# A change to a kernel

A Trainium2 kernel in raw Bass. Each change is traced through the code before it is run; then its result is given, and at the end why.

## The inputs

From the reference program:

~~~python
D_MODEL = 1024
BATCH = 1
SEQ = 256
DEPTH = 2
MEM_TOKENS = 256
HEAD_DIM = 64
MIX_WIDTH = D_MODEL
MEM_HEADS = 4
MEM_WIDTH = MEM_HEADS * HEAD_DIM
MAIN_WIDTH = MIX_WIDTH - MEM_WIDTH
S5_GROUP_DIM = 16
S5_GROUPS = MAIN_WIDTH // S5_GROUP_DIM
S5_STATE = 64
S5_DT_MIN = 0.001
S5_DT_MAX = 0.1
MOBA_HEADS = MAIN_WIDTH // HEAD_DIM
MOBA_KV_HEADS = 4
MOBA_GROUP = MOBA_HEADS // MOBA_KV_HEADS
KV_WIDTH = MOBA_KV_HEADS * HEAD_DIM
MOBA_BLOCK = 256
MOBA_TOP_BLOCKS = 3
MOBA_Q_CHUNK = 16
D_FF_DENSE = 256 * ((8 * D_MODEL // 3 + 255) // 256)
N_EXPERTS = 8
TOP_K = 2
D_FF_EXPERT = 7 * D_MODEL // 2
N_A_LAYERS = DEPTH // 2
RMS_EPS = 1e-6
NEG_INF = -1e30
kernel_name = "yoco_s5_moba_mem_moe_trunk"
~~~

The reference program's inputs, by name, type and shape:

~~~text
x: float32 [1, 256, 1024]
mem: float32 [1, 256, 1024]
l0_mix_norm: float32 [1024]
l0_w_in: float32 [1024, 1024]
l0_s5_lam_re: float32 [48, 64]
l0_s5_lam_im: float32 [48, 64]
l0_s5_log_dt: float32 [48]
l0_s5_b_re: float32 [48, 64, 16]
l0_s5_b_im: float32 [48, 64, 16]
l0_s5_c_re: float32 [48, 16, 64]
l0_s5_c_im: float32 [48, 16, 64]
l0_s5_d: float32 [768]
l0_s5_w_glu: float32 [768, 768]
l0_s5_b_glu: float32 [768]
l0_mem_norm: float32 [1024]
l0_w_mem_k: float32 [1024, 256]
l0_w_mem_v: float32 [1024, 256]
l0_mem_q_gain: float32 [64]
l0_mem_k_gain: float32 [64]
l0_w_out: float32 [1024, 1024]
l0_ffn_norm: float32 [1024]
l0_ffn_w_gate: float32 [1024, 2816]
l0_ffn_w_up: float32 [1024, 2816]
l0_ffn_w_down: float32 [2816, 1024]
kv_norm: float32 [1024]
kv_w_k: float32 [1024, 256]
kv_w_v: float32 [1024, 256]
kv_k_gain: float32 [64]
l1_mix_norm: float32 [1024]
l1_w_in: float32 [1024, 1024]
l1_moba_q_gain: float32 [64]
l1_mem_norm: float32 [1024]
l1_w_mem_k: float32 [1024, 256]
l1_w_mem_v: float32 [1024, 256]
l1_mem_q_gain: float32 [64]
l1_mem_k_gain: float32 [64]
l1_w_out: float32 [1024, 1024]
l1_ffn_norm: float32 [1024]
l1_moe_router: float32 [1024, 8]
l1_moe_w_gate: float32 [8, 1024, 3584]
l1_moe_w_up: float32 [8, 1024, 3584]
l1_moe_w_down: float32 [8, 3584, 1024]
~~~

## The kernel

This version passes the check below. Parts that the changes do not touch are left out, as marked.

~~~python
import math
import numpy as np
import concourse.bass as bass
from concourse import mybir
from contextlib import ExitStack
P = 128
T = 256
TM = T // P
D = 1024
KT = D // P
HD = 64
GROUPS, GDIM, NSTATE = 48, 16, 64
# ... lines 13 to 15 left out
CHUNKS = T // STEPS
# ... lines 17 to 31 left out
def trunk(nc, w, out):
    fp, f32r, i32 = mybir.dt.float32, mybir.dt.float32r, mybir.dt.int32
    ALU, ACT, AX = mybir.AluOpType, mybir.ActivationFunctionType, mybir.AxisListType
    ctx = ExitStack()
    with ctx:
        ctx.enter_context(nc.allow_non_contiguous_dma(reason="short head gain vectors"))
        sems = {}
        def S(name):
            if name not in sems:
                sems[name] = ctx.enter_context(nc.semaphore(name))
            return sems[name]
        BASE, RING_END, END = -(-nc.sbuf_base // 64) * 64, NSLOT * SLOT, 53200
        ring = nc.alloc_sbuf_tensor_at("ring", [P, RING_END], fp, offset=BASE)
        work = nc.alloc_sbuf_tensor_at("work", [P, END - RING_END], fp, offset=BASE + 4 * RING_END)
        PS = [ctx.enter_context(nc.psum_tensor(f"bank{b}", [P, 512], fp)) for b in range(8)]
# ... lines 47 to 70 left out
        CT = at(CT0, KT, T)
# ... lines 72 to 99 left out
        KX = 24576
# ... lines 101 to 104 left out
        VX = at(CT0, 2, PAIRS, CHUNKS)
# ... lines 106 to 139 left out
        PB0, PT0, QT0 = at(HS0, 4, 2 * T), at(A0, 4, 2 * T), at(KX, 4, T, rows=HD)
# ... lines 141 to 143 left out
        HTHL = hi_lo("ht_hl", HT0, 2, KT, T)
        CTH0 = hi_lo("ct_hi", B0, KT, T)
        HTLO1 = hi_lo("ht_lo", A0, KT, T)
        CTL0 = hi_lo("ct_lo", B0 + 2048, KT, T)
# ... lines 148 to 181 left out
        def q_scale(tag, h):
            return hrs[:, 16:24].rearrange("p (m h) -> p m h", m=TM)[:, :, h] if tag == "m0" else \
# ... lines 184 to 188 left out
        M0_HEADS = [(h, QT0[:, h], kT0[:, h], vM[0][:, :, h * HD:(h + 1) * HD], 6 + h // 2) for h in range(4)]
        A1_HEADS = [(h, QT1[half(h), h // 2], kTkv[half(h), h // 3], VKV[:, :, (h // 3) * HD:(h // 3 + 1) * HD], h // 2)
# ... lines 191 to 214 left out
        stream += [("kv", kv_pair("kv_w_k", "kv_w_v")),
# ... lines 216 to 218 left out
                   ("wout1b", cols("l1_w_out", 512, 512)), ("wout1b_hi", [])]
# ... lines 220 to 241 left out
        uses, units = [0] * 8, {}
# ... lines 243 to 258 left out
        def unit(pe, key, b, turn=None):
            n = uses[b]
            uses[b] += 1
            units[key] = (b, n)
# ... lines 263 to 266 left out
            return PS[b]
        def ready(ins, key):
            ins.then_inc(bank_full[units[key][0]], 1)
        def got(eng, key, turn=None):
            b, n = units[key]
            eng.wait_ge(bank_full[b], n + 1 if turn is None else turn.value(n + 1, PER[b]))
            return PS[b]
        def free(ins, key):
            ins.then_inc(bank_free[units[key][0]], 1)
        def read_out(eng, key, turn=None):
            b, n = units[key]
            eng.wait_ge(bank_free[b], n + 1 if turn is None else turn.value(n + 1, PER[b]))
# ... lines 279 to 329 left out
        def _(pe):
# ... lines 331 to 344 left out
            def wide(name, tag, h, ms, banks, xs, stage, ahead=None, done=None):
# ... lines 346 to 359 left out
                item_done[name] = item_done[name + "_hi"] = units[(tag, h, ms[-1])]
            def transpose(o, i, rows=P):
                return nc.tensor.transpose(o, i, ident[0:rows, 0:rows])
            def idle_products(b, n):
                pe.wait_ge(bank_free[b], uses[b])
                for _ in range(n):
                    mm(PS[b][:, 0:P], lhsT=ident, rhs=ident, start=True, stop=True)
# ... lines 367 to 386 left out
            def proj_half(name, src, tag, h, banks, cols=None, between=None):
# ... lines 388 to 398 left out
                item_done[name] = units[(tag, h, TM - 1)]
# ... lines 400 to 402 left out
            idle_products(5, 12)
# ... lines 404 to 419 left out
            def proj_kv(name, src, tag, banks, ahead=None):
# ... lines 421 to 431 left out
                item_done[name] = units[(tag, TM - 1)]
# ... lines 433 to 503 left out
            def attention(tag, heads, masked, pbuf, pt_sb, banks):
                LB, PB = banks
                ng = len(heads) // 2
                def logits(n):
# ... lines 508 to 514 left out
                    for m in range(TM):
                        for a in range(2):
                            _, q, k, _, _ = heads[2 * n + a]
# ... lines 518 to 534 left out
                def outs(n):
                    for a in range(2):
                        read_out(pe, (tag, "PT", n, a))
                    p = unit(pe, (tag, "O", n), PB[(2 * n + 1) % len(PB)])
                    for kt_ in range(TM):
                        for a in range(2):
                            m0 = P if kt_ and masked(2 * n + a) else 0
                            last = mm(p[64 * a:64 * a + 64, m0:T], lhsT=heads[2 * n + a][3][:, kt_],
                                      rhs=pt_sb[:, (n % 2) * 2 + a, kt_ * T:(kt_ + 1) * T - m0],
                                      start=(kt_ == 0), stop=(kt_ == TM - 1), skip_group_check=True)
                    ready(last, (tag, "O", n))
                return logits, flip, outs, ng
            lg, fl, ou, ng = attention("m0", M0_HEADS, lambda h: False, PB0, PT0, ((0, 1, 2, 3), (6, 7)))
# ... lines 548 to 575 left out
            idle_products(3, 3)
# ... lines 577 to 580 left out
            for n in range(6):
# ... lines 582 to 584 left out
                    last = mm(p[:, 0:T], lhsT=s[:, k * wn + n0:k * wn + n0 + P], rhs=GT6[:, k], start=(k == 0), stop=(k == 5))
                ready(last, ("glu", n))
                if n == 0:
                    for m in range(TM):
                        read_out(pe, ("q0T", m))
                        read_out(pe, ("mkT", 0, m))
                if n < 2:
                    lg(n)
                if n == 3 or n == 5:
                    item_done["glua" if n == 3 else "glub"] = units[("glu", n)]
            fl(0)
            def state_space_and_memory(k):
                if k == 3:
                    ou(0)
                    fl(1)
                if k == 6:
                    ou(1)
# ... lines 602 to 608 stand in the diff
                    read_out(pe, parts[m])
                    for k in (2 * q, 2 * q + 1):
                        last = transpose(p[:, (k % 2) * T + m * P:(k % 2) * T + (m + 1) * P], XS[:, m, k * P:(k + 1) * P])
                ready(last, ("T" + tag, q))
            wide("wout0a", "wout0", 0, (0, 1), (0, 1), (CTH0, CTL0), "wout0", state_space_and_memory)
            mem_keys(1, (6, 7))
            wide("wout0b", "wout0", 1, (0,), (4,), (CTH0, CTL0), "wout0")
            for q in range(2):
                flip_cols("f0", q, 6 + q, [("wout0", 0, m) for m in range(TM)])
            wide("wout0b", "wout0", 1, (1,), (5,), (CTH0, CTL0), "wout0")
            st[0] += len(f_last)
            for n, (kind, c, j) in enumerate(fparts):
                nf = FCH[c] // P
                if kind == "g" and j == 0:
                    hp = [unit(pe, ("h", c, f), 4 * (c > 0) + f) for f in range(nf)]
                if kind == "d" and j == 0:
                    pe.wait_ge(S("hid_lo"), c + 1)
# ... lines 626 to 648 left out
                else:
                    h, kpp = "gu".index(kind), PART // FCH[c]
                    for kk_ in range(kpp):
# ... lines 652 to 654 left out
                        for f in range(nf):
                            o = kk_ * FCH[c] + f * P
                            last = three(hp[f][:, h * T:(h + 1) * T], [w_[:, o:o + P] for w_ in hl],
                                         [HTHL[:, x, k] for x in range(2)], h == 0 and k == 0, k == KT - 1,
# ... lines 659 to 665 left out
            proj_kv("kv", CT, "kv", (0, 1), lambda k: pe.wait_ge(S("ct_kv_act" if k < 4 else "ct_kv_dve"), k % 4 // 2 + 1))
            for q in range(4):
                read_out(pe, ("Tkv", q))
            for m in range(TM):
                wide("win1a", "win1", 0, (m,), (4 + m,), (HTHL[:, 0], HTLO1), "win1")
# ... lines 671 to 677 left out
            def win1b(m, ahead=None):
                wide("win1b", "win1", 1, (m,), (m,), (HTHL[:, 0], HTLO1), "win1", ahead)
# ... lines 680 to 693 left out
                    ready(last, ("q1T", 2 * h + b))
            lg, fl, ou, ng = attention("a1", A1_HEADS, lambda h: h < 12, PB1, PT1, ((4, 5, 6, 7), (2, 3)))
            win1b(0, keys_and_queries)
            pe.wait_ge(S("kT_halves"), 2)
            pe.wait_ge(S("mask_b"), 2)
            for b in range(2):
                read_out(pe, ("q1T", b))
            lg(0)
            lg(1)
            win1b(1)
            for m in range(TM):
                read_out(pe, ("mkT", 1, m))
            w1 = weight_halves("wout1a")
            acc1 = []
            def out_block(k):
                if k == 0:
                    item("wout1a")
# ... lines 711 to 717 stand in the diff
                    if k == KT - 1:
                        ready(last, ("wout1", 0, m))
            for n in range(ng):
                fl(n)
                if n == 2:
                    for b in range(2, 4):
                        read_out(pe, ("q1T", b))
                if n + 2 < ng:
                    lg(n + 2)
                if n == 0:
                    q_pairs(1, (0, 1))
                if n + 2 >= ng:
                    out_block(n - 2)
                ou(n)
                if 2 <= n and n + 2 < ng:
                    out_block(n - 2)
            for k in range(ng - 2, KT):
                out_block(k)
            item_done["wout1a"] = item_done["wout1a_hi"] = units[("wout1", 0, TM - 1)]
            wide("wout1b", "wout1", 1, (0,), (6,), (HTHL[:, 0], HTHL[:, 1]), "wout1b", None, 0)
            for q in range(2):
                flip_cols("f1", q, 2 + q, [("wout1", 0, m) for m in range(TM)])
            wide("wout1b", "wout1", 1, (1,), (7,), (HTHL[:, 0], HTHL[:, 1]), "wout1b", None, 0)
            idle_products(6, 3)
            for q in range(2, 4):
                flip_cols("f1", q, 2 + q, [("wout1", 1, m) for m in range(TM)])
            idle_products(6, 5)
            pe.wait_ge(S("ld_router"), 16)
            p = unit(pe, "router", 0)
            for q in range(4):
                read_out(pe, ("Tf1", q))
                for m in range(TM):
                    for k in (2 * q, 2 * q + 1):
# ... lines 751 to 757 stand in the diff
            for col, terms in ((0, ((TRIB, 0),)), (1, ((ONESB, 0), (TRIB, 1))), (2, ((ONESB, 0), (ONESB, 1)))):
                for q, (mat, m) in enumerate(terms):
                    last = mm(p[:, col * NE:(col + 1) * NE], lhsT=mat[:, :], rhs=SELB[:, m * NE:(m + 1) * NE],
                              start=(q == 0), stop=(q == len(terms) - 1), skip_group_check=True)
            ready(last, "place")
            y_base = [0, 0]
            def gather(turn, key):
                for b in range(2):
                    p = unit(pe, (key, "xg", b), 7 - b, turn)
                    for kk_ in range(4):
                        k = 4 * b + kk_
                        for m in range(TM):
                            last = mm(p[:, kk_ * CAP:(kk_ + 1) * CAP], lhsT=HS[:, m, k * P:(k + 1) * P],
                                      rhs=PICK[:, m], start=(kk_ == 0 and m == 0), stop=(m == TM - 1),
                                      skip_group_check=True)
                    ready(last, (key, "xg", b))
# ... lines 774 to 782 left out
            def expert(turn, key):
# ... lines 784 to 793 left out
                for n in range(NPT):
# ... lines 795 to 811 left out
                    else:
# ... lines 813 to 815 left out
                        for a in range(4):
# ... lines 817 to 819 left out
                            if n == FLIP0 and a == 1:
                                flip(0)
                                p = PS[units[(key, "gu", c, 0)][0]]
                        if j == 1:
                            ready(last, (key, "gu", c, "gu".index(kind)))
                    if n not in ends_bank:
                        last.then_inc(S("part_used"), 1)
                    if n in SC_AT:
                        scatter(turn, key, turn, *SC_AT[n])
                    if n in FLIP_AT and n != FLIP0:
                        flip(FLIP_AT[n])
                    if n == GT_AT:
                        pe.wait_ge(S("pgate"), turn.count("pgate", 1))
                        p2 = unit(pe, (key, "gt"), 7, turn)
                        for m in range(TM):
                            transpose(p2[0:CAP, m * P:(m + 1) * P], PICK[:, m])
                        for m in range(TM):
                            last = mm(p2[0:CAP, T:T + 1], lhsT=PICK[:, m], rhs=GWC[:, m], start=(m == 0), stop=(m == TM - 1),
                                      skip_group_check=True)
                        ready(last, (key, "gt"))
# ... lines 840 to 846 stand in the diff
            idle_products(5, 4)
            def passes(key, first, end):
                base = list(uses)
                y_base[:] = uses[4:6]
                with pe.Fori(first, end) as i:
                    expert(Turn(i, first), key)
                for b in range(8):
                    assert uses[b] - base[b] == PER[b], (b, uses[b] - base[b])
                    uses[b] = base[b] + PER[b] * (end - first)
                for n, m in SC_AT.values():
                    scatter(Turn(end, first), (key, "end"), None, n, m)
            pe.wait_ge(S("flag"), 1)
            over = pe.value_load(flag[0:1, 0:1], min_val=0, max_val=1)
            passes("main", 0, NE)
            with pe.If(over > 0):
                pe.wait_ge(S("gate_zero"), 1)
                passes("over", NE, PASSES * NE)
# ... lines 864 to 872 left out
        def _(sp):
# ... lines 874 to 877 left out
            def load_static(n):
                for dst, src in stream[n][1]:
                    sp.dma_start(dst(at(slot_of(n) * SLOT, SLOT)), src).then_inc(full[slot_of(n)], 16)
            for m in range(TM):
                sp.dma_start(XS[:, m], w["x"][0, m * P:(m + 1) * P, :]).then_inc(S(f"ld_x{m}"), 16)
            def load(dst, src, sem):
                sp.dma_start(dst, src).then_inc(S(sem), 16)
            for n in range(NA):
# ... lines 886 to 891 left out
                else:
                    if n >= 6:
                        got(sp, ("m0", "L", 1, 1) if s == NSLOT - 1 else ("yT", 2))
# ... lines 895 to 965 left out
        def _(pool):
            g = nc.gpsimd
            n_chain = [0]
            def link(ins):
                n_chain[0] += 1
                ins.then_inc(S("pool_chain"), 1)
                pool.wait_ge(S("pool_chain"), n_chain[0])
# ... lines 973 to 978 left out
            def root(tag, n, src, dst, width):
                pool.wait_ge(S("ss_" + tag), n)
                link(g.tensor_scalar(src, src, 1.0 / width, EPS, ALU.mult, ALU.add))
                g.tensor_tensor(dst, src, mh[:, 0:src.shape[-1]], ALU.pow).then_inc(S("rs_" + tag), 1)
# ... lines 983 to 988 left out
            def complex_sums(dst, tag, n0, ops):
                for n in range(PAIRS // 2):
                    pool.wait_ge(S("prods"), 4 * (n0 + n + 1))
                    b = (n0 + n) % 2
                    for ri in range(2):
                        last = g.tensor_tensor(dst[:, ri, 2 * n:2 * n + 2], prod[:, b, 2 * ri].rearrange("p (j c) -> p j c", j=2),
                                               prod[:, b, 2 * ri + 1].rearrange("p (j c) -> p j c", j=2), ops[ri])
                        if ri:
                            last.then_inc(S("s5_" + tag), 1)
            complex_sums(Wt, "w", 0, (ALU.subtract, ALU.add))
            pool.wait_ge(S("s5_w"), 12)
            for ri in range(2):
                for g2 in range(2):
                    g.tensor_copy(W0bd[g2 * 64:(g2 + 1) * 64, ri, :, g2 * GDIM:(g2 + 1) * GDIM],
                                  Wt[g2 * 64:(g2 + 1) * 64, ri, :, 7 * GDIM:8 * GDIM]).then_inc(S("s5_w0"), 1)
                    pool.wait_ge(S("s5_w0"), 2 * ri + g2 + 1)
            complex_sums(CA, "ca", 12, (ALU.add, ALU.subtract))
            got(pool, ("Bm", 11))
            g.memset(Tm[:, 1], 0.0).then_inc(S("tm_zero"), 1)
            root("mk0", 1, hss[:, 0:8], hrs[:, 0:8], HD)
            root("q0", 1, hss[:, 16:24], hrs[:, 16:24], HD)
            root("mk1", 1, hss[:, 8:16], hrs[:, 8:16], HD)
            for n in range(6):
# ... lines 1012 to 1023 stand in the diff
            got(pool, ("ffn", 3))
            link(g.memset(TRI, 1.0))
            g.memset(ONES, 1.0).then_inc(S("tri"), 1)
            link(g.memset(MSK, 0.0))
            g.affine_select(out=TRI, in_=TRI, compare_op=ALU.is_gt, fill=0.0, base=0,
                            pattern=[[1, P]], channel_multiplier=-1).then_inc(S("tri"), 1)
            g.affine_select(out=MSK, in_=MSK, compare_op=ALU.is_ge, fill=NEG, base=0,
                            pattern=[[-1, P]], channel_multiplier=1).then_inc(S("tri"), 1)
            pool.wait_ge(S("tri"), 3)
            g.tensor_copy(IDB[:, :], ident).then_inc(S("mask_b"), 1)
            g.tensor_copy(MSKB[:, :], MSK).then_inc(S("mask_b"), 1)
            g.tensor_copy(TRIB[:, :], TRI).then_inc(S("tri_b"), 1)
            g.tensor_copy(ONESB[:, :], ONES).then_inc(S("tri_b"), 1)
# ... lines 1037 to 1044 stand in the diff
            ac = nc.scalar.activation
            def load(dst, src, sem):
                act.dma_start(dst, src).then_inc(S(sem), 16)
            load(lam_r.rearrange("j (g p) -> j g p", g=2), w["l0_s5_lam_re"].rearrange("(g j) p -> j g p", g=2), "ld_lam")
            load(lam_i.rearrange("j (g p) -> j g p", g=2), w["l0_s5_lam_im"].rearrange("(g j) p -> j g p", g=2), "ld_lam")
            load(ldt, w["l0_s5_log_dt"].rearrange("(g j) -> j g", g=2), "ld_lam")
            for r, name in ((G_MIX0, "l0_mix_norm"), (G_MEM0, "l0_mem_norm"), (G_FFN0, "l0_ffn_norm"), (G_KV, "kv_norm"),
                            (G_MIX1, "l1_mix_norm"), (G_MEM1, "l1_mem_norm"), (G_FFN1, "l1_ffn_norm")):
                load(grow[r:r + 8, :], w[name].rearrange("(r p) -> r p", p=P), "ld_gains")
            load(grow[G_BGLU:G_BGLU + 6, :], w["l0_s5_b_glu"].rearrange("(r p) -> r p", p=P), "ld_gains")
            def square(src, tag, col, ld=None):
                for m in range(TM):
                    if ld:
                        act.wait_ge(S(f"{ld}{m}"), 16)
                    ac((at(12288, TM, D) if src is MEMR else HS)[:, m], src[:, m], ACT.Square,
                       accum_out=ss[:, col + m:col + m + 1]).then_inc(S("ss_" + tag), 1)
            def scale_rows(src, tag, col, done):
                act.wait_ge(S("rs_" + tag), 1)
                for m in range(TM):
                    ac(HS[:, m], src[:, m], ACT.Copy, scale=rs[:, col + m:col + m + 1]).then_inc(S(done), 1)
# ... lines 1065 to 1074 left out
            free(ac(gT, p[:, 0:G_ROWS], ACT.Copy), "gT")
            read_out(act, "gT")
            def gains_out(key, q, outs):
                p = got(act, (key, q))
                for dst, row in outs:
                    for a in range(2):
                        k = 2 * q + a
                        last = ac(dst[:, k], p[:, a * T:(a + 1) * T], ACT.Copy, scale=gT[:, row + k:row + k + 1])
# ... lines 1083 to 1086 left out
            def kv_out(tag, col, rows, vals):
                for m in range(TM):
                    p = got(act, (tag, m))
                    ac(rows(m), p[:, 0:256], ACT.Copy, scale=rs[:, col + m:col + m + 1])
                    free(ac(vals(m), p[:, 256:512], ACT.Copy, scale=rs[:, col + m:col + m + 1]), (tag, m))
            act.wait_ge(S("rs_mem"), 1)
            act.wait_ge(S("rs_x0"), 1)
            def win0_out(h):
                for m in range(TM):
                    p = got(act, ("win0", h, m))
                    free(ac(HS[:, m, h * 512:(h + 1) * 512], p[:, :], ACT.Copy, scale=rs[:, 2 + m:3 + m]), ("win0", h, m))
# ... lines 1098 to 1101 left out
            for ri in range(2):
                p = got(act, ("cT", ri))
                free(ac(cT[:, ri], p[:, 0:PAIRS * GDIM], ACT.Copy, scale=1.0 if ri == 0 else -1.0), ("cT", ri))
            for s in range(0, STEPS, 2):
                act.wait_ge(S(f"u_step{s}"), 32)
                ac(U5[:, :, s * GDIM:(s + 1) * GDIM], U4[:, s].rearrange("p (g i) -> p g i", i=GDIM), ACT.Copy).then_inc(S("u5_act"), 1)
            kv_out("mkv0", 0, lambda m: mkrow(0, m), lambda m: vM[0][:, m])
            def clear(x, n):
                return ac(x.rearrange("p (a b) -> p a b", b=P), ident.unsqueeze(1).to_broadcast([P, n // P, P]), ACT.Copy, scale=0.0)
            for n in range(12):
                if n % 4 == 0:
                    p = got(act, ("Ug", n // 4))
                    free(ac(Ug[:, n * 4:n * 4 + 16].rearrange("p a (r b) -> p a r b", r=SL),
                            p[:, :].rearrange("p (a b r) -> p a r b", a=16, r=SL), ACT.Copy), ("Ug", n // 4))
                p = got(act, ("Bm", n))
                ri, jq = n // 6, n % 6
                free(ac(Bm[:, ri, jq * 4:jq * 4 + 4], p[:, :].rearrange("p (a c) -> p a c", a=4), ACT.Copy), ("Bm", n))
            act.wait_ge(S("s5_w0"), 4)
            clear(Tm[:, 0], STEPS * PAIRS * GDIM).then_inc(S("tm_zero"), 1)
            for n in range(3):
                p = got(act, ("V", n))
                dst, src = (VX[:, n, 0:16], p[:, :].rearrange("p (j c) -> p j c", c=CHUNKS)) if n < 2 else \
                    (VX[:, :, 16:24], p[:, :].rearrange("p (r j c) -> p r j c", r=2, c=CHUNKS))
                free(ac(dst, src, ACT.Copy), ("V", n))
# ... lines 1126 to 1128 left out
            for n in range(2):
                p = got(act, ("K", n))
                nq = (4, 2)[n]
                for a in range(4):
                    j0 = 16 * n + a
                    last = ac(Kst[:, :, j0:j0 + 4 * nq - 3:4],
                              p[32 * a:32 * a + 32, 0:nq * P].rearrange("p (q k o) -> p k q o", q=nq, k=STEPS), ACT.Copy)
                free(last, ("K", n))
            def mem_keys_out(l):
                for m in range(TM):
                    got(act, ("mkT", l, m))
                for m in range(TM):
                    p = got(act, ("mkT", l, m))
                    if l:
                        cp = ac(kT1[:, :, m * P:(m + 1) * P], p[:, 0:2 * P].rearrange("p (h t) -> p h t", h=2), ACT.Copy,
                                scale=gp[:, 1:2])
                    else:
                        cp = ac(kT0[:, :, m * P:(m + 1) * P], p[0:HD, :].rearrange("p (h t) -> p h t", h=4), ACT.Copy,
                                scale=gp[0:HD, 0:1])
                    free(cp, ("mkT", l, m))
            for m in range(TM):
                p = got(act, ("q0T", m))
                free(ac(QT0[:, :, m * P:(m + 1) * P], p[0:HD, :].rearrange("p (h t) -> p h t", h=4), ACT.Copy), ("q0T", m))
            clear_carried(1)
            toeplitz(act, 1)
            act.wait_ge(S("scan"), 1)
            act.wait_ge(S("xbd_zero"), 2)
            for g2 in range(2):
# ... lines 1157 to 1162 stand in the diff
                hi_, _, x = weight_part(name, c * PART, PART)
                ac(hi_, x, ACT.Copy).then_inc(S(stage + "_hi"), 1)
            def softmax(tag, n, pbuf, masked, heads):
                for a in range(2):
                    act.wait_ge(S(tag + "_max"), 2 * n + a + 1)
                    p = PS_OF(tag, n, a)
                    for m in range(TM):
                        nk = P * (m + 1) if masked(2 * n + a) else T
                        c = 2 * a + m
                        last = ac(pbuf[:, (n % 2) * 2 + a, m * T:m * T + nk], p[:, m * T:m * T + nk], ACT.Exp,
                                  bias=snm[:, n % 2, c:c + 1], scale=q_scale(tag, heads[2 * n + a][0])[:, m:m + 1], accum_out=ssum[:, n % 2, c:c + 1])
                    free(last, (tag, "L", n, a))
            def PS_OF(tag, n, a):
                return PS[units[(tag, "L", n, a)][0]]
            def pt_out(tag, n, pt, masked):
                for a in range(2):
                    p = got(act, (tag, "PT", n, a))
                    d = pt[:, (n % 2) * 2 + a]
                    nk = T + P if masked(2 * n + a) else 2 * T
                    free(ac(d[:, 0:nk], p[:, 0:nk], ACT.Copy), (tag, "PT", n, a))
            kv_out("mkv1", 0, lambda m: mkrow(1, m), lambda m: vM[1][:, m])
            for n in range(3):
                p = got(act, ("Y", n))
                ac(Ysb[:, :, n * P + 64:(n + 1) * P].rearrange("p k (a o) -> p k a o", a=4),
                   p[64:128, :].rearrange("p (a k o) -> p k a o", a=4, k=STEPS), ACT.Copy).then_inc(S("y_act"), 1)
            for n in range(3):
                p = got(act, ("yT", n))
                for g2 in range(2):
                    last = ac(GT6[:, g2 * 3 + n].rearrange("p (b r k) -> p b r k", r=SL, k=STEPS),
                              p[:, :].rearrange("p (k g r b) -> p g b r k", k=STEPS, g=2, r=SL)[:, g2], ACT.Gelu_apprx_tanh)
                free(last, ("yT", n))
            act.wait_ge(S("gp"), 3)
            mem_keys_out(0)
            for n in range(6):
                if n == 2:
                    for i in range(2):
                        softmax("m0", i, PB0, lambda h: False, M0_HEADS)
                if n >= 2:
                    act.wait_ge(S("ct0"), n - 1)
                p = got(act, ("glu", n))
                free(ac(SIG[:, n % 2], p[:, 0:T], ACT.Sigmoid, bias=gT[:, G_BGLU + n:G_BGLU + n + 1]), ("glu", n))
# ... lines 1204 to 1212 stand in the diff
                    gains_out("T" + tag, q, outs)
            def norm(tag, col, parts, rows=True):
                for key in parts:
                    read_out(act, key)
                square(XS, tag, col)
                if tag == "f0":
                    mem_keys_out(1)
                if rows:
                    scale_rows(XS, tag, col, "rows_" + tag)
            def f_hi(n):
                kind, c, j = fparts[n]
                it = NAMES.index(f"{kind}{c}")
                if j == 0:
                    act.wait_ge(full[slot_of(it)], need[it])
                if n >= NFP:
                    f_free(act, n - NFP)
                ac(FPART[:, n % NFP, 0], at(slot_of(it) * SLOT + j * PART, PART), ACT.Copy).then_inc(S("f_hi"), 1)
            act.wait_ge(S("ct0"), 6)
            for n in range(2):
                got(act, ("m0", "O", n))
# ... lines 1233 to 1235 left out
            for q in range(4):
                p = got(act, ("Tf0", q))
                for a in range(2):
                    k = 2 * q + a
                    last = ac(HTHL[:, 0, k], p[:, a * T:(a + 1) * T], ACT.Copy, scale=gT[:, G_FFN0 + k:G_FFN0 + k + 1])
# ... lines 1241 to 1247 left out
            for n in range(NFP, len(fparts) + NFP):
# ... lines 1249 to 1256 left out
                if n - NFP in f_bank and fparts[n - NFP][0] == "u":
# ... lines 1258 to 1261 left out
                    ac(HIDHL[:, c % 2, 0, 0:nf], HID0[:, 0:nf], ACT.Copy).then_inc(S("hid_hi"), 1)
            for q in range(2):
                p = got(act, ("Tkv", q))
                for a in range(2):
                    last = ac(CT[:, 2 * q + a], p[:, a * T:(a + 1) * T], ACT.Copy, scale=gT[:, G_KV + 2 * q + a:G_KV + 2 * q + a + 1])
                last.then_inc(S("ct_kv_act"), 1)
            norm("kv", 2, [("ffn", b) for b in range(4)], rows=False)
            for q in range(4):
# ... lines 1270 to 1272 left out
                for a in range(2):
                    k = 2 * q + a
                    last = ac(HTHL[:, 0, k], p[:, a * T:(a + 1) * T], ACT.Copy, scale=gT[:, G_MIX1 + k:G_MIX1 + k + 1])
                last.then_inc(S("ht1_hi"), 1)
            for c in range(4):
                weights_hi("win1a", "win1", c)
            for c in range(4):
                weights_hi("win1b", "win1", c)
            act.wait_ge(S("rs_kv"), 1)
            kv_out("kv", 2, lambda m: KVR[:, m], lambda m: VKV[:, m])
            for c in range(4):
                weights_hi("wout1a", "wout1", c)
            def win1_out(h, m):
                p = got(act, ("win1", h, m))
                free(ac(HS[:, m, h * 512:(h + 1) * 512], p[:, :], ACT.Copy, scale=rs[:, 2 + m:3 + m]), ("win1", h, m))
            def q_pairs_out(b):
                p = got(act, ("q1T", b))
# ... lines 1290 to 1314 stand in the diff
                    act.wait_ge(full[e_slot(q)], q_turn.weights(e_need(q)))
                ac(w_hi(n), at(e_slot(q) * SLOT + j * HALF, HALF), ACT.Copy).then_inc(S("hi"), 1)
            got(act, ("a1", "O", ng - 1))
            for n in range(3):
                hi(n, Turn(0, 0))
            for q in range(2):
                gains_out("Tf1", q, [(HTF, G_FFN1)])
            for m in range(TM):
                read_out(act, ("wout1", 1, m))
                ac(HS[:, m], XS[:, m], ACT.Square, accum_out=ss[:, m:m + 1]).then_inc(S("ss_f1"), 1)
            scale_rows(XS, "f1", 0, "rows_f1")
            act.wait_ge(S("rt_d"), 1)
            ac(EX, LG, ACT.Exp).then_inc(S("rt_e"), 1)
            def xg_out(turn, key):
                for b in range(2):
                    p = got(act, (key, "xg", b), turn)
                    for a in range(4):
                        k = 4 * b + a
                        last = ac(XG[:, 0, k], p[:, a * CAP:(a + 1) * CAP], ACT.Copy, scale=gT[:, G_FFN1 + k:G_FFN1 + k + 1])
                    last.then_inc(S("hi_small"), 1)
            def expert(turn, key):
                later = Turn(turn.i + 1, turn.start)
                for n in range(FIRST, NPT + FIRST):
# ... lines 1338 to 1345 left out
                    if k in FLIP_AT:
                        p = got(act, (key, "aT", FLIP_AT[k]), turn)
                        ac(AT[FLIP_AT[k] % 2][:, 0].rearrange("p f t -> p (f t)"), p[:, 0:4 * CAP], ACT.Copy).then_inc(S("hi_small"), 1)
                    if k == GT_AT:
                        p = got(act, (key, "gt"), turn)
                        ac(PICKTR[0:CAP], p[0:CAP, 0:T], ACT.Copy)
                        free(ac(GC[0:CAP], p[0:CAP, T:T + 1], ACT.Copy), (key, "gt"))
# ... lines 1353 to 1355 left out
                for b in range(2):
                    p = got(act, (key, "y", b), turn)
                    ac(YRHL[0:CAP, 0, b * 512:(b + 1) * 512], p[0:CAP, :], ACT.Copy,
# ... lines 1359 to 1373 left out
        def _(dve):
            v = nc.vector
            n_chain = [0]
            def link(ins):
                n_chain[0] += 1
                ins.then_inc(S("dve_chain"), 1)
                dve.wait_ge(S("dve_chain"), n_chain[0])
                return ins
            tt, tsc = v.tensor_tensor, v.tensor_scalar
            def zeros(x, n):
                z = ident.unsqueeze(1).to_broadcast([P, n // P, P])
                return tt(x.rearrange("p (a b) -> p a b", b=P), z, z, ALU.subtract)
# ... lines 1386 to 1424 left out
            link(tt(t1, t1, t2, ALU.subtract))
            link(tt(fi, t1, zi, ALU.mult))
            def cmul(dr, di, ar, ai_, br, bi, n):
# ... lines 1428 to 1431 left out
                link(tt(dr, w0, w1, ALU.subtract))
# ... lines 1433 to 1512 left out
            def carry(w_, b0, nb, src, dst):
# ... lines 1514 to 1518 left out
                d_ = dst.rearrange("p (o j) b -> p o j b", o=2)
# ... lines 1520 to 1543 left out
            def maxima(tag, n, masked, heads):
                for a in range(2):
# ... lines 1546 to 1551 left out
                    else:
                        last = v.tensor_reduce(out=snm[:, n % 2, c:c + 2], in_=p[:, :].rearrange("p (m k) -> p m k", m=2),
                                               axis=AX.X, op=ALU.max, negate=True)
                    link(last)
                    q = q_scale(tag, heads[2 * n + a][0])
                    tt(snm[:, n % 2, c:c + 2], snm[:, n % 2, c:c + 2], q, ALU.mult).then_inc(S(tag + "_max"), 1)
            def normalise(tag, n, pbuf, masked):
                for a in range(2):
                    read_out(dve, (tag, "L", n, a))
                    link(v.reciprocal(srec[:, n % 2, 2 * a:2 * a + 2], ssum[:, n % 2, 2 * a:2 * a + 2]))
                    for m in range(TM):
                        nk = P * (m + 1) if masked(2 * n + a) else T
                        x = pbuf[:, (n % 2) * 2 + a, m * T:m * T + nk]
                        last = tsc(x, x, srec[:, n % 2, 2 * a + m:2 * a + m + 1], None, ALU.mult)
                    last.then_inc(S(tag + "_p"), 1)
            def weights_lo(name, stage, h, c):
# ... lines 1568 to 1576 stand in the diff
                free(v.tensor_copy(Ysb[:, :, n * P:n * P + 64].rearrange("p k (a o) -> p k a o", a=4),
                                   p[0:64, :].rearrange("p (a k o) -> p k a o", a=4, k=STEPS)), ("Y", n))
                if n == 0:
                    dve.wait_ge(S("rs_mk0"), 1)
                    r = heads_of(MKR[0].rearrange("p a b -> p (a b)"))
                    tt(r, r, hrs[:, 0:8].unsqueeze(2).to_broadcast([P, 8, HD]), ALU.mult).then_inc(S("mk0_rows"), 1)
            for m in range(TM):
                read_out(dve, ("mkv1", m))
            dve.wait_ge(S("ss_q0"), 1)
            head_norm([(heads_of(MKR[1].rearrange("p a b -> p (a b)")), 8)], 8, "mk1", 8, sq0, "mk1_rows")
            for n in range(6):
                if n == 2:
                    dve.wait_ge(S("rs_q0"), 1)
                    maxima("m0", 0, no, M0_HEADS)
                    maxima("m0", 1, no, M0_HEADS)
                    normalise("m0", 0, PB0, no)
                    normalise("m0", 1, PB0, no)
                read_out(dve, ("glu", n))
                tt(CT[:, n], SIG[:, n % 2], GT6[:, n], ALU.mult).then_inc(S("ct0"), 1)
# ... lines 1596 to 1604 stand in the diff
                    p = got(dve, key)
                    x = XS[:, m, h * 512:(h + 1) * 512]
                    free(tt(x, x, p[:, :], ALU.add), key)
            def cols_out(tag, outs):
                for q in (0, 2):
                    p = got(dve, ("T" + tag, q))
                    for dst, row in outs:
                        for a in range(2):
                            k = 2 * q + a
                            last = tsc(dst[:, k], p[:, a * T:(a + 1) * T], gT[:, row + k:row + k + 1], None, ALU.mult)
                    free(last, ("T" + tag, q))
            def f_lo(n):
                kind, c, j = fparts[n]
                it = NAMES.index(f"{kind}{c}")
                dve.wait_ge(S("f_hi"), n + 1)
                tt(FPART[:, n % NFP, 1], at(slot_of(it) * SLOT + j * PART, PART), FPART[:, n % NFP, 0].bitcast(fp),
                   ALU.subtract).then_inc(S("f_lo"), 1)
# ... lines 1622 to 1624 left out
            for q in range(4):
# ... lines 1626 to 1628 left out
                p = PS[units[("Tf0", q)][0]]
                for a in range(2):
                    k = 2 * q + a
                    last = v.scalar_tensor_tensor(HTHL[:, 1, k], p[:, a * T:(a + 1) * T], gT[:, G_FFN0 + k:G_FFN0 + k + 1],
                                                  HTHL[:, 0, k].bitcast(fp), ALU.mult, ALU.subtract)
                free(last, ("Tf0", q))
            n_sg = 0
            for n in range(NFP, len(fparts) + NFP):
# ... lines 1637 to 1647 left out
                if n - NFP + 1 in f_bank and n - NFP + 1 < len(fparts) and fparts[n - NFP + 1][0] == "u":
# ... lines 1649 to 1655 left out
                    for f in range(FCH[c] // P):
# ... lines 1657 to 1660 left out
                        free(tt(HID0[:, f], SG0[:, f], PS[units[("h", c, f)][0]][:, T:2 * T], ALU.mult), ("h", c, f))
                if n - NFP in f_bank and fparts[n - NFP][0] == "u":
# ... lines 1663 to 1665 left out
                    tt(HIDHL[:, c % 2, 1, 0:nf], HID0[:, 0:nf], HIDHL[:, c % 2, 0, 0:nf].bitcast(fp),
                       ALU.subtract).then_inc(S("hid_lo"), 1)
# ... lines 1668 to 1672 left out
            for q in (2, 3):
                p = got(dve, ("Tkv", q))
                for a in range(2):
                    last = tsc(CT[:, 2 * q + a], p[:, a * T:(a + 1) * T], gT[:, G_KV + 2 * q + a:G_KV + 2 * q + a + 1], None, ALU.mult)
                last.then_inc(S("ct_kv_dve"), 1)
            for q in range(4):
                dve.wait_ge(S("ht1_hi"), q + 1)
                p = PS[units[("Tkv", q)][0]]
                for a in range(2):
                    k = 2 * q + a
                    last = v.scalar_tensor_tensor(HTLO1[:, k], p[:, a * T:(a + 1) * T], gT[:, G_MIX1 + k:G_MIX1 + k + 1],
                                                  HTHL[:, 0, k].bitcast(fp), ALU.mult, ALU.subtract)
# ... lines 1685 to 1708 left out
            read_out(dve, "kvT")
            for i in range(2):
                v.tensor_copy(kTkv[half(1 - i), i:4:2], kTkv[half(i), i:4:2]).then_inc(S("kT_halves"), 1)
            q_pairs_out(0)
            q_squares(1, 0, "q1b")
            ca = lambda h: h < 12
            dve.wait_ge(S("rs_q1a"), 1)
            ng = len(A1_HEADS) // 2
            for n in range(2):
                maxima("a1", n, ca, A1_HEADS)
            for n in range(2):
                normalise("a1", n, PB1, ca)
            q_squares(1, 1, "q1b")
            for n in range(ng):
                if n == 2:
                    dve.wait_ge(S("rs_q1b"), 1)
                if n + 2 < ng:
# ... lines 1726 to 1732 stand in the diff
                    for c in range(2 * (n + 2 - ng), 2 * (n + 2 - ng) + 2):
                        weights_lo("wout1b", "wout1b", 0, c)
            link(v.memset(LOWER, 0.0))
            for e in range(1, NE):
                last = v.memset(LOWER[:, e, 0:e], 1.0)
            link(last)
            def lo(turn, n):
                q, j = n // 2, n % 2
                dve.wait_ge(S("hi"), turn.count("hi", n + 1))
                tt(LO[e_slot(q)][:, j * HALF:(j + 1) * HALF], at(e_slot(q) * SLOT + j * HALF, HALF), w_hi(n).bitcast(fp),
                   ALU.subtract).then_inc(S("lo"), 1)
            residual([(0, m, ("wout1", 0, m)) for m in range(TM)])
            lo(Turn(0, 0), 0)
            lo(Turn(0, 0), 1)
            residual([(1, 0, ("wout1", 1, 0))])
            lo(Turn(0, 0), 2)
            residual([(1, 1, ("wout1", 1, 1))])
# ... lines 1750 to 1773 left out
            tt(LG, LG, vt[:, 0:2].unsqueeze(2).to_broadcast([P, TM, NE]), ALU.subtract).then_inc(S("rt_d"), 1)
# ... lines 1775 to 1779 left out
            def xg_out(turn, key):
                for b in range(2):
                    dve.wait_ge(S("hi_small"), b + 1 if turn is None else turn.count("hi_small", NC_E + b + 1))
                    p = PS[7 - b]
                    for a in range(4):
                        k = 4 * b + a
                        last = v.scalar_tensor_tensor(XG[:, 1, k], p[:, a * CAP:(a + 1) * CAP], gT[:, G_FFN1 + k:G_FFN1 + k + 1],
                                                      XG[:, 0, k].bitcast(fp), ALU.mult, ALU.subtract)
# ... lines 1788 to 1792 left out
            def expert(turn, key):
                later = Turn(turn.i + 1, turn.start)
                for n in range(FIRST, NPT + FIRST):
# ... lines 1796 to 1804 left out
                    if k in FLIP_AT:
                        dve.wait_ge(S("hi_small"), turn.count("hi_small", FLIP_AT[k] + 1))
                        a_hl = AT[FLIP_AT[k] % 2]
                        free(tt(a_hl[:, 1].rearrange("p f t -> p (f t)"), PS[6][:, 0:4 * CAP],
                                a_hl[:, 0].rearrange("p f t -> p (f t)").bitcast(fp), ALU.subtract), (key, "aT", FLIP_AT[k]))
# ... lines 1810 to 1818 left out
                for b in range(2):
                    dve.wait_ge(S("yr_hi"), turn.count("yr_hi", b + 1))
                    free(v.scalar_tensor_tensor(YRHL[0:CAP, 1, b * 512:(b + 1) * 512], PS[4 + b][0:CAP, :], GC[0:CAP],
                                                YRHL[0:CAP, 0, b * 512:(b + 1) * 512].bitcast(fp),
                                                ALU.mult, ALU.subtract), (key, "y", b))
# ... lines 1824 to 1878 left out
~~~

## The check

Each version is built for the chip and then run in the instruction-level simulator with its race detector on. The run must end, and the outputs must be finite and agree with the reference within bounds. A version can fail by a data race, a semaphore race, a deadlock, NaN or inf, wrong values, a read of memory that it has not written, or a refusal by the build. The simulator fills memory that was never written with NaN and refuses most reads of bytes that still belong to an earlier tile.

## Change 1, to the kernel above

~~~diff
--- before.py
+++ after.py
@@ -602,7 +602,7 @@
                 if k < 6:
                     pe.wait_ge(S("ct0_lo"), k + 1)
                 else:
-                    pe.wait_ge(S("m0_ct"), k - 5)
+                    read_out(pe, ("m0", "O", k - 6))
             def flip_cols(tag, q, b, parts):
                 p = unit(pe, ("T" + tag, q), b)
                 for m in range(TM):
@@ -711,7 +711,7 @@
                     acc1.extend(unit(pe, ("wout1", 0, m), m) for m in range(TM))
                 if k % 2 == 0:
                     pe.wait_ge(S("wout1_lo"), k // 2 + 1)
-                pe.wait_ge(S("a1_ct"), k + 1)
+                read_out(pe, ("a1", "O", k))
                 for m in range(TM):
                     last = three(acc1[m][:, :], [HTHL[:, x, k, m * P:(m + 1) * P] for x in range(2)],
                                  [w_[:, k * 512:(k + 1) * 512] for w_ in w1], k == 0, k == KT - 1)
@@ -751,7 +751,7 @@
                         last = mm(p[:, m * NE:(m + 1) * NE], lhsT=HTF[:, k, m * P:(m + 1) * P], rhs=ROUT[:, k],
                                   start=(k == 0 and m == 0), stop=(k == KT - 1), skip_group_check=True)
             ready(last, "router")
-            idle_products(6, 8)
+            idle_products(6, 5)
             pe.wait_ge(S("sel"), 1)
             pe.wait_ge(S("tri_b"), 2)
             p = unit(pe, "place", 1)
@@ -840,7 +840,7 @@
                     if n == XG_AT:
                         pe.wait_ge(S("pick"), turn.count("pick", 1))
                         gather(turn, key)
-            idle_products(7, 7)
+            idle_products(7, 3)
             pe.wait_ge(S("pick"), 1)
             pe.wait_ge(S("rows_f1"), TM)
             gather(None, "first")
@@ -1012,12 +1012,7 @@
                 pool.wait_ge(S("ct0"), n + 1)
                 link(g.tensor_copy(CTH0[:, n], CT[:, n]))
                 g.tensor_tensor(CTL0[:, n], CT[:, n], CTH0[:, n].bitcast(fp), ALU.subtract).then_inc(S("ct0_lo"), 1)
-            def o_halves(tag, n, dst, k, low):
-                read_out(pool, (tag, "O", n))
-                link(g.tensor_copy(dst[:, k], CT[:, k]))
-                g.tensor_tensor(low[:, k], CT[:, k], dst[:, k].bitcast(fp), ALU.subtract).then_inc(S(tag + "_ct"), 1)
-            for n in range(2):
-                o_halves("m0", n, CTH0, 6 + n, CTL0)
+            got(pool, ("m0", "O", 1))
             g.memset(ONESF, 1.0).then_inc(S("ones_f"), 1)
             root("f0", 2, ss[:, 0:2], rs[:, 0:2], D)
             root("kv", 2, ss[:, 2:4], rs[:, 2:4], D)
@@ -1037,8 +1032,6 @@
             root("kvh", 1, hss[:, 0:8], hrs[:, 0:8], HD)
             root("q1a", 2, hss[:, 8:24], hrs[:, 8:24], HD)
             root("q1b", 2, hss[:, 24:40], hrs[:, 24:40], HD)
-            for n in range(8):
-                o_halves("a1", n, HTHL[:, 0], n, HTHL[:, 1])
             root("f1", 2, ss[:, 0:2], rs[:, 0:2], D)
         @block.scalar
         def _(act):
@@ -1157,6 +1150,9 @@
                 g_ = slice(g2 * 64, (g2 + 1) * 64)
                 ac(Xbd[g_, 1, :, g2 * 32 + SB:g2 * 32 + CHUNKS], VX[g_, 1, :, 0:CHUNKS - SB], ACT.Copy).then_inc(S("xbd"), 1)
                 ac(Xbd[g_, 1, :, g2 * 32 + 1:g2 * 32 + SB], VX[g_, 1, :, CHUNKS - SB:CHUNKS - 1], ACT.Copy).then_inc(S("xbd"), 2)
+            def o_hi(tag, n, dst, heads):
+                p = got(act, (tag, "O", n))
+                ac(dst[:, heads[2 * n][4]], p[:, 0:T], ACT.Copy).then_inc(S(tag + "_o_hi"), 1)
             def weights_hi(name, stage, c):
                 if c == 0:
                     weights_there(act, name)
@@ -1204,9 +1200,12 @@
                 if n in (3, 4):
                     for c in range(2 * (n - 3), 2 * (n - 3) + 2):
                         weights_hi("wout0a", "wout0", c)
-            for n in range(2):
-                pt_out("m0", n, PT0, lambda h: False)
+            pt_out("m0", 0, PT0, lambda h: False)
+            o_hi("m0", 0, CTH0, M0_HEADS)
+            pt_out("m0", 1, PT0, lambda h: False)
             for c in range(4):
+                if c == 2:
+                    o_hi("m0", 1, CTH0, M0_HEADS)
                 weights_hi("wout0b", "wout0", c)
             def cols_out(tag, outs):
                 for q in (1, 3):
@@ -1290,25 +1289,28 @@
                 free(ac(QT1[:, 2 * b:2 * b + 2], p[:, :].rearrange("p (h t) -> p h t", h=2), ACT.Copy), ("q1T", b))
             for m in range(TM):
                 win1_out(0, m)
+            weights_hi("wout1b", "wout1b", 0)
             p = got(act, "kvT")
             for i in range(2):
                 cp = ac(kTkv[half(i), i:4:2], p[half(i), :].rearrange("p (h t) -> p h t", h=2), ACT.Copy,
                         scale=gp[half(i), 2:3])
             free(cp, "kvT")
+            weights_hi("wout1b", "wout1b", 1)
             q_pairs_out(1)
             win1_out(1, 0)
+            weights_hi("wout1b", "wout1b", 2)
             ng = len(A1_HEADS) // 2
             for n in range(2):
                 softmax("a1", n, PB1, lambda h: h < 12, A1_HEADS)
+            weights_hi("wout1b", "wout1b", 3)
             win1_out(1, 1)
             for n in range(ng):
                 pt_out("a1", n, PT1, lambda h: h < 12)
                 if n == 0:
                     q_pairs_out(3)
+                o_hi("a1", n, HTHL[:, 0], A1_HEADS)
                 if n + 2 < ng:
                     softmax("a1", n + 2, PB1, lambda h: h < 12, A1_HEADS)
-                if 2 <= n < 6:
-                    weights_hi("wout1b", "wout1b", n - 2)
             def hi(n, q_turn):
                 q, j = n // 2, n % 2
                 if j == 0:
@@ -1568,9 +1570,10 @@
                 dve.wait_ge(S(stage + "_hi"), 4 * h + c + 1)
                 hi_, lo_, x = weight_part(name, c * PART, PART)
                 tt(lo_, x, hi_.bitcast(fp), ALU.subtract).then_inc(S(stage + "_lo"), 1)
-            def o_out(tag, n, heads):
-                p = got(dve, (tag, "O", n))
-                free(v.tensor_copy(CT[:, heads[2 * n][4]], p[:, 0:T]), (tag, "O", n))
+            def o_lo(tag, n, dst, low, heads):
+                dve.wait_ge(S(tag + "_o_hi"), n + 1)
+                k = heads[2 * n][4]
+                free(tt(low[:, k], PS[units[(tag, "O", n)][0]][:, 0:T], dst[:, k].bitcast(fp), ALU.subtract), (tag, "O", n))
             no = lambda h: False
             for n in range(3):
                 p = got(dve, ("Y", n))
@@ -1596,9 +1599,10 @@
                 if n in (3, 4):
                     for c in range(2 * (n - 3), 2 * (n - 3) + 2):
                         weights_lo("wout0a", "wout0", 0, c)
-            o_out("m0", 0, M0_HEADS)
-            o_out("m0", 1, M0_HEADS)
+            o_lo("m0", 0, CTH0, CTL0, M0_HEADS)
             for c in range(4):
+                if c == 2:
+                    o_lo("m0", 1, CTH0, CTL0, M0_HEADS)
                 weights_lo("wout0b", "wout0", 1, c)
             def residual(keys):
                 for h, m, key in keys:
@@ -1726,7 +1730,7 @@
                     maxima("a1", n + 2, ca, A1_HEADS)
                 if n == 0:
                     q_pairs_out(2)
-                o_out("a1", n, A1_HEADS)
+                o_lo("a1", n, HTHL[:, 0], HTHL[:, 1], A1_HEADS)
                 if n + 2 < ng:
                     normalise("a1", n + 2, PB1, ca)
                 else:
~~~

### Trace

1. The diff, hunk by hunk.
 - PE, `state_space_and_memory`: for k = 6, 7 the wait on `m0_ct` becomes `read_out(pe, ("m0", "O", k - 6))`, a wait on a `bank_free`.
 - PE, `out_block`: `a1_ct` becomes `read_out(pe, ("a1", "O", k))`.
 - PE: two `idle_products` counts shrink (bank 6 from 8 to 5, bank 7 from 7 to 3).
 - Pool: `o_halves` goes, for m0 and for a1. `got(pool, ("m0", "O", 1))` stands before the ONESF memset.
 - ACT: new `o_hi`, PSUM to `dst[:, k]`, increments `<tag>_o_hi`. Called for CTH0 (m0) and HTHL[:, 0] (a1). The `weights_hi("wout1b", ...)` calls move earlier.
 - DVE: `o_out` becomes `o_lo`: waits `<tag>_o_hi`, writes `low[:, k]` from PSUM minus hi, then frees the bank. `weights_lo` for wout0b c = 0, 1 now precedes the second m0 call.

2. Indices. M0_HEADS has fifth element `6 + h // 2`, so `heads[2 * n][4]` is 6 for n = 0 and 7 for n = 1. A1_HEADS has `h // 2`, so n = 0, 3, 7 give 0, 3, 7. The removed Pool calls used `6 + n` and `n`: the same columns. `wide` takes `(CTH0, CTL0)` for wout0 and `out_block` takes `HTHL[:, x, k, ...]`, so hi and lo land where they are read.

3. Operand legality. `ac(dst[:, k], p[:, 0:T], ACT.Copy)` reads PSUM and writes SBUF, as the `Tf0` code does into HTHL[:, 0]. `tt(low[:, k], PS[...][:, 0:T], dst[:, k].bitcast(fp), ALU.subtract)` has one PSUM and one SBUF input; the Trainium skill on PSUM allows VectorE at most one PSUM tensor input. Values: hi is the rounded copy and lo is the exact value minus hi, the same split that Pool made from an fp32 CT copy. No numerical change.

4. Who orders the new bytes? PE `read_out` waits `bank_free[b] >= n + 1`. The increment is attached to the DVE subtraction, which waited `m0_o_hi >= n + 1`, attached to the ACT copy. So both halves are complete when PE passes. Could another increment meet the count early? A bank's uses are freed one after another, and for O the only `free` is now in `o_lo`; `o_hi` does not free. The key also exists when PE traces the wait: k = 6 calls `ou(1)` before the `read_out`, and `out_block(k)` always follows `ou(k)`: k = 0 after ou(2), k = 4 at n = 6, k = 6 and 7 after the loop.

5. PSUM bank conflict between ACT and DVE on one bank? `o_hi` and `o_lo` read the same O bank. DVE starts only after `o_hi` increments at completion, so the reads do not overlap. The next PE write of that bank comes through `unit`, whose wait lines are left out, but its accounting is `bank_free`, incremented only by `o_lo`.

6. m0 deadlock question. PB is (6, 7), and O takes `PB[(2 * n + 1) % 2]` = bank 7 for both n. PE at k = 3 issues `ou(0)`, then `fl(1)`, which needs P-banks back, so it may wait for O 0 to be freed. That free needs ACT `o_hi("m0", 0)`. ACT runs pt_out 0, o_hi 0, pt_out 1; DVE runs o_lo 0 first. No cycle; the old back-to-back pt_out order would have closed one, and the diff splits it.
 Second call: ACT does wout0b parts 0 and 1, then o_hi 1; DVE mirrors this (c = 0, 1, then o_lo 1). PE at k = 6 issues ou(1), waits O 0, then waits O 1 at k = 7. ACT must not need the end of wout0a before o_hi 1. `weights_there` and the slot order are left out. In the preceding version no wout0b part on ACT stood before anything that PE needed for wout0a, so this is a real new dependence. The printed SP waits in that neighbourhood are `("m0", "L", 1, 1)` or `("yT", 2)`, both earlier on PE than wout0a. Nothing printed closes a cycle.

7. wout1b parts moved. Part 0 now follows `win1_out(0, m)`, so ACT knows win1a is done; parts 1 to 3 follow kvT, win1_out(1, 0) and the two softmaxes. `weights_there(act, "wout1b")` may wait for a load whose slot must first be freed. If the slot's former holder were win1b, ACT would block before copying kvT out, and PE's `win1b(0, keys_and_queries)` may need that copy: a possible cycle. The slot table and NSLOT are left out; the stream ends with `wout1b` and `("wout1b_hi", [])`. The position right after the win1a read-out fits a hi slot inherited from win1a. This stays a residual risk, without a line that makes it a fault. DVE's wait for `wout1b_hi` at n = 6, 7 is met earlier than before.

8. a1 deadlock, by trips. PB is (2, 3), so O is always bank 3.
 - n = 0: PE fl(0), lg(2), q_pairs(1), ou(0). ACT pt_out 0, q_pairs_out(3), o_hi 0, softmax 2. DVE maxima 2, q_pairs_out(2), o_lo 0, normalise 2. o_hi 0 needs ou(0), whose needs (PT copied, lg(2) on banks freed by softmax 0) are earlier on ACT. softmax 2 needs maxima 2, which precedes o_lo on DVE.
 - n = 3: PE fl(3) needs normalise 3, made in DVE's trip 1; lg(5) needs softmax 3, made in ACT's trip 1. o_hi 3 then waits only for ou(3).
 - n = 6, 7: PE runs out_block(4), then ou(6). `read_out` of O 4 was already met by DVE's trip 4. out_block(7) waits o_lo 7, which precedes DVE's wout1b parts of that trip. No cycle.

9. Overwriting HTHL while still read? `win1b` products read HTHL[:, 0]. ACT's first a1 o_hi comes after `win1_out(1, 1)`, whose `got` waits the last product of `("win1", 1, 1)`; the TensorE page states that matmuls complete in program order. HTHL[:, 1] was last read by the kv products (through CT, on the same bytes), before win1 on PE, and DVE's o_lo follows o_hi. Both closed.
 CTH0 column 6: ACT writes after `got` of O 0, which PE issues after `ct0_lo >= 3`; PE itself reads columns 6 and 7 only later.

10. DVE's wout0b lo parts 0 and 1 used to follow `got(O, 1)`. Now they follow only `wout0_hi >= 5, 6` and o_lo 0. The location of `lo_` is set in a left-out line; the stream entries give one slot for the name and one for `_hi`, which suits a lo in the source slot. No printed overlap with PT0 or QT0.

11. Pool. `got(pool, ("m0", "O", 1))` replaces the wait for O 1 to be freed before the ONESF memset. It still orders Pool after every PE read of PT0, QT0 and V in ou(1). What it no longer covers is only o_hi 1 and o_lo 1, which touch bank 7 and CTH0/CTL0; ONESF's address is left out. The removed a1 block leaves `root("f1", 2, ...)`, which waits `ss_f1` itself. CT columns 6 and 7 are not written for m0, and the next use of CT, kv, writes each column before `proj_kv` reads it.

12. Idle counts: `idle_products` never changes `uses` and waits `bank_free[b] >= uses[b]` as before. Only time changes, and real waits follow both.

13. Weighing. No certain fault was found. The riskiest access is the ACT write of HTHL[:, 0, 0], closed by `p = got(act, ("win1", h, m))` for (1, 1). Of the possible faults, a ring-slot cycle from the moved `weights_hi` calls would come first, then an overlap in left-out layout. The forecast is a pass.

Verdict before the run: it passes the check (chance of passing: 80 in 100).

### Result

The version passed the check. It also gave the right result on a Trainium2 chip.

## Why change 1 passed

A near version failed with a data race:

~~~text
RaceCondition: Single-core race (core 0)
WRITE(work_50) without proper synchronization with prior op READ(work_50) which is PE instruction #675, but this WRITE is only synchronized with PE instructions through #674.
Prior Instruction I-876 :  PE Matmult wait:S[bank_free6]>=5 out=[dt.float32@bank6_set:[[512, 128], [1, 128]]] in=[dt.float32@work_50_set+23552:[[24528, 128], [1, 128]], dt.float32@work_50_set+2048:[[24528, 128], [1, 128]]] start_tensor_calc=True stop_tensor_calc=True is_transpose=True tile_size=(128, 128) tile_position=(0, 0) 
Current Instruction I-5499 :  PL Memset out=[dt.float32@work_50_set+2048:[[24528, 128], [1, 128]]] mode=Const constant=1065353216  update:S[ones_f]++1
~~~

From that version to this one:

~~~diff
--- before.py
+++ after.py
@@ -1013,4 +1013,5 @@
                 link(g.tensor_copy(CTH0[:, n], CT[:, n]))
                 g.tensor_tensor(CTL0[:, n], CT[:, n], CTH0[:, n].bitcast(fp), ALU.subtract).then_inc(S("ct0_lo"), 1)
+            got(pool, ("m0", "O", 1))
             g.memset(ONESF, 1.0).then_inc(S("ones_f"), 1)
             root("f0", 2, ss[:, 0:2], rs[:, 0:2], D)
~~~

The place that could most easily have broken is `g.memset(ONESF, 1.0)` on Pool. The removed `o_halves` loop carried `read_out(pool, (tag, "O", n))`, which also held the memset behind PE's attention work. `got(pool, ("m0", "O", 1))` replaces it.

In the near version, which differs only by lacking that line, the last printed Pool wait on another engine before the memset is `pool.wait_ge(S("ct0"), n + 1)`, at most 6. That reaches PE no further than the last `glu` product. The next PE work is `fl(0)`. The message fits: `I-5499`, the Memset that updates `ones_f`, is ordered through PE #674, while #675, transpose `I-876`, reads the same bytes at +2048. Likely #675 is the first transpose of `fl(0)`, reading `PB0`; the message names neither.

With the line, Pool waits for the increment attached to the last product of `ou(1)`. PE issues `fl(0)` and `fl(1)` before `ou(1)`. The deciding rule comes from the Trainium skill on TensorE: matmuls complete in program order and a transpose is a matmul, so their reads are over.

The new hi/lo split holds because `o_lo` waits for `o_hi`, and only `o_lo` frees the `O` use of the bank that PE waits for.

The trace in hindsight. The forecast was right. Step 4 decided the new handoff; step 11 found the wait that matters but only partly its purpose.

Step 11 is false in "every PE read of PT0, QT0 and V in ou(1)": `outs` reads `pt_sb` and `heads[2 * n + a][3]`, so PT0 and V; QT0 is a logits operand, read earlier. It did not name the transposes before `ou(1)`, the kind of read that raced in the near version.

Step 6's claim that the old order "would have closed one" rests on left-out bank choices in `flip`; not run. Steps 7 and 10 rested on left-out slot and layout lines. The pass settles both for the simulator's run, and the correct chip result agrees with it.

To carry over. When a block moves off an engine, list the waits it carried and check what that engine writes next: a later write to reused memory may have been ordered behind another engine's reads only by those waits.
